# A change to a kernel

A Trainium2 kernel in raw Bass. Each change is traced through the code before it is run; then its result is given, and at the end why.

## The inputs

From the reference program:

~~~python
D_MODEL = 1024
BATCH = 1
SEQ = 128
DEPTH = 2
DEC_BATCH = 1
DEC_SEQ = 256
PAST_LEN = 128
GRID_W = 64
A_WIDTH = D_MODEL // 4
B_WIDTH = D_MODEL // 4
C_WIDTH = D_MODEL // 2
MIX_WIDTH = A_WIDTH + B_WIDTH + C_WIDTH
N_HEADS_ATTN = 8
HEAD_DIM = C_WIDTH // N_HEADS_ATTN
POOL_WINDOWS = (2, 4, 8, 16)
N_POOL_GROUPS = 4
POOL_GROUP_C = B_WIDTH // N_POOL_GROUPS
NA_ROWS_MAX = 8
NA_COLS = 16
NA_QB = NA_COLS
NA_KB = 2 * NA_COLS
PEER_HEADS = 8
PEER_KEYS = 128
PEER_EXPERTS = PEER_KEYS * PEER_KEYS
PEER_TOPK = 16
PEER_QDIM = 256
PEER_HALF = PEER_QDIM // 2
PEER_CHUNK = 128
IN_COLS = 3 * A_WIDTH + B_WIDTH + 3 * C_WIDTH
IN_SPLITS = [A_WIDTH, 2 * A_WIDTH, 3 * A_WIDTH, 3 * A_WIDTH + B_WIDTH,
             3 * A_WIDTH + B_WIDTH + C_WIDTH, 3 * A_WIDTH + B_WIDTH + 2 * C_WIDTH]
N_MOD = 6
EPS = 1e-6
NEG_INF = -1e30
kernel_name = 'hybrid_conv_pool_natten_peer_diffusion_step'
_drawn_inputs = setup_inputs
def setup_inputs(seed: int = 0) -> dict:
    key = jax.random.key(seed)
    ks = jax.random.split(key, 21)
    nrm = jax.random.normal
    f32 = jnp.float32
    D = D_MODEL
    return {
        'x_prompt': nrm(ks[0], (BATCH, SEQ, D), f32),
        'x_sample': nrm(ks[1], (DEC_BATCH, DEC_SEQ, D), f32),
        'c': nrm(ks[2], (DEC_BATCH, D), f32),
        'cache_k': nrm(ks[3], (DEC_BATCH, DEPTH, N_HEADS_ATTN, PAST_LEN, HEAD_DIM), f32),
        'cache_v': nrm(ks[4], (DEC_BATCH, DEPTH, N_HEADS_ATTN, PAST_LEN, HEAD_DIM), f32),
        'c_ctx': nrm(ks[5], (D,), f32),
        'norm1_g': 1.0 + 0.1 * nrm(ks[6], (DEPTH, D), f32),
        'norm2_g': 1.0 + 0.1 * nrm(ks[7], (DEPTH, D), f32),
        'w_ada': nrm(ks[8], (DEPTH, D, N_MOD * D), f32) * (0.5 * D ** -0.5),
        'b_ada': 0.02 * nrm(ks[9], (DEPTH, N_MOD * D), f32),
        'w_in': nrm(ks[10], (DEPTH, D, IN_COLS), f32) * D ** -0.5,
        'conv_w': nrm(ks[11], (DEPTH, 3, A_WIDTH), f32) * 3 ** -0.5,
        'pool_w': nrm(ks[12], (DEPTH, N_POOL_GROUPS, POOL_GROUP_C, POOL_GROUP_C), f32) * POOL_GROUP_C ** -0.5,
        'pool_scale': 1.0 + 0.1 * nrm(ks[13], (DEPTH, B_WIDTH), f32),
        'rpb': 0.1 * nrm(ks[14], (DEPTH, N_HEADS_ATTN, 2 * NA_ROWS_MAX - 1, 2 * NA_COLS - 1), f32),
        'w_out': nrm(ks[15], (DEPTH, MIX_WIDTH, D), f32) * MIX_WIDTH ** -0.5,
        'peer_wq': nrm(ks[16], (DEPTH, D, PEER_HEADS * PEER_QDIM), f32) * D ** -0.5,
        'peer_subkeys': nrm(ks[17], (DEPTH, PEER_HEADS, 2, PEER_KEYS, PEER_HALF), f32) * PEER_HALF ** -0.5,
        'peer_u': nrm(ks[18], (DEPTH, PEER_EXPERTS, D), f32) * D ** -0.5,
        'peer_v': nrm(ks[19], (DEPTH, PEER_EXPERTS, D), f32) * 0.5,
        'final_g': 1.0 + 0.1 * nrm(ks[20], (D,), f32),
    }
def setup_inputs(seed=0):
    import zlib
    import numpy as np
    out = dict(_drawn_inputs(seed))
    spreads = {}
    factors = {'rpb': 7.575}
    for name, (base, spread) in spreads.items():
        noise = np.random.default_rng([zlib.crc32(name.encode()), seed]).standard_normal(out[name].shape)
        drawn = base * np.exp(spread * noise) if base else spread * noise
        out[name] = __import__('jax').numpy.asarray(drawn.astype(out[name].dtype))
    for name, factor in factors.items():
        out[name] = (out[name] * factor).astype(out[name].dtype)
    return out
~~~

## The kernel

This version passes the check below. Parts that the changes do not touch are left out, as marked.

~~~python
from contextlib import ExitStack
import numpy as np
import concourse.bass as bass
from concourse import mybir
F32 = mybir.dt.float32
F32R = mybir.dt.float32r
U32 = mybir.dt.uint32
BF16 = mybir.dt.bfloat16
ALU = mybir.AluOpType
ACT = mybir.ActivationFunctionType
AX = mybir.AxisListType
P = 128
D = 1024
KC = D // P
DEPTH = 2
TCTX, TLAT = 128, 256
T = TCTX + TLAT
TB = T // P
SEGS = ((0, TCTX), (TCTX, T))
EPS = 1e-6
WCOLS = 256
AW = D // 4
CW = D // 2
NH, HD = 8, 64
SCALE = HD ** -0.5
# ... lines 26 to 29 left out
PAD = 8
PW = T + 4 * PAD
SEG_AT = (PAD, TCTX + 3 * PAD)
# ... lines 33 to 35 left out
G = 4
NG = NB // G
NEG = -3.0e38
ROW_ADA, ROW_G1, ROW_G2, ROW_PS, ROW_CONV, ROW_FG, NROWS = 0, 48, 56, 64, 66, 72, 80
SH1, SC1, GT1, SH2, SC2, GT2 = (KC * i for i in range(6))
C_ID, C_ONE, C_IOTA, C_RCNT = 0, 128, 256, 384
NCONST = C_RCNT + 2 * T
# ... lines 43 to 51 stand in the diff
WR = 4
AR = 4
U_PER = NB // 2
V_PER = 2 * NG
SP_OUT0, SP_WQ0 = 2 * N_IN, 2 * (N_IN + N_OUT)
# ... lines 57 to 64 stand in the diff
PIECES = 8
GATE_PIECES = {0: (0, 1, 2), 1: (3, 4, 5), 2: (6, 7)}
TAIL_PIECES = {2: (3,), 3: (4,)}
ROUTE_STEPS = 16
BASE = 16512
class Signal:
    def __init__(self, nc, ctx, name, per, credit=0):
        self.sem = ctx.enter_context(nc.semaphore(name))
        self.per, self.credit = per, credit
    def at(self, l, k):
        return l * self.per + (self.credit + k)
class Chain:
    def __init__(self, eng, sig, base, per):
        self.eng, self.sem, self.base, self.per, self.n = eng, sig.sem, base, per, 0
    def then(self, ins, passed=None):
        self.n += 1
        ins.then_inc(self.sem, 1)
        self.eng.wait_ge(self.sem, self.base + self.n)
        if passed is not None:
            self.eng.sem_inc(passed.sem, 1)
    def close(self):
        assert self.n == self.per, (self.n, self.per)
def build(nc, x_t, c_t, c_rows, vecs_t, w_ada, w_mod, w_in, w_out, w_q, subkeys_t, u_t, v_t, bias_t, pool_t, ck_t, cv_t, consts,
          y_t, k_t, v_n):
    ctx = ExitStack()
    place = [BASE]
    def at(name, shape, dtype=F32, offset=None):
        size = (2 if dtype == BF16 else 4) * int(np.prod(shape[1:]))
        if offset is None:
            offset = place[0]
            place[0] += -(-size // 32) * 32
        assert offset + size <= nc.sbuf_usable_end, (name, offset + size)
        return nc.alloc_sbuf_tensor_at(name, list(shape), dtype, offset=offset)
# ... lines 98 to 102 left out
    vecs = at("vecs", [P, NROWS])
# ... lines 104 to 111 left out
    h_hi = at("h_hi", [P, KC, T], F32R)
    h_lo = at("h_lo", [P, KC, T], F32R)
    u_hi = at("u_hi", [P, 2, KC, P], F32R)
    u_lo = at("u_lo", [P, 2, KC, P], F32R)
    arena = place[0]
    branch = at("branch", [P, 6, T])
    pool_in = at("pool_in", [P, 2, PW])
    pool_s = at("pool_s", [P, 2, PW])
    pool_r = at("pool_r", [P, 2, PW])
    pool_d = at("pool_d", [P, 2, T])
    conv_u = at("conv_u", [P, 2, T])
    qT = at("qT", [P, 4, T])
    kT = at("kT", [P, 4, T])
    vN = at("vN", [P, TB, CW])
    y = at("y", [P, KC, T])
    cV = at("cV", [P, CW])
    cKT = at("cKT", [P, 4, P])
    bias = at("bias", [P, 2, NH, TLAT])
    norm_t = at("norm_t", [P, 3, T])
    pool_blk = at("pool_blk", [P, 2, P])
    mod_raw = at("mod_raw", [P, 8 * P])
    pr = at("pr", [P, 3, KEYS])
    prT = at("prT", [P, 2, 3, P])
    rcnt = at("rcnt", [P, 2, T])
    place[0] = arena
    act_h = at("act_h", [P, AR, T])
    hidden_end = place[0]
    s_sb = at("s_sb", [P, HP, NK])
    s_all = at("s_all", [P, TB - 1, HP, NK])
# ... lines 141 to 155 left out
    place[0] = hidden_end
# ... lines 157 to 167 left out
    ps = ctx.enter_context(nc.psum_tensor([P, 8, 512], F32))
# ... lines 169 to 171 left out
    ones = cst[:, C_ONE:C_ONE + P]
    iota = cst[:, C_IOTA:C_IOTA + P]
    def S(name, per, credit=0):
        return Signal(nc, ctx, name, per, credit)
# ... lines 176 to 181 left out
    vec_rdy = S("vec_rdy", 1)
    w_ld = [S(f"w_ld{i}", 16 * FILLS) for i in range(WR)]
    mix_ld = S("mix_ld", 16)
    w_used = S("w_used", W_PER[0])
    sq_rdy = S("sq_rdy", 2 * KC)
# ... lines 187 to 193 left out
    ada_evac = S("ada_evac", 2)
    ada_tr = S("ada_tr", 2)
    mods_rdy = S("mods_rdy", 2)
    mods_ch = S("mods_ch", 2)
    sh_rdy = S("sh_rdy", 3 * 4)
# ... lines 199 to 206 stand in the diff
    pad_rdy = S("pad_rdy", 1)
    poolw_ld = S("poolw_ld", 16)
# ... lines 209 to 216 stand in the diff
    nmax_rdy = S("nmax_rdy", NU)
    exp_rdy = S("exp_rdy", NU, credit=3)
    pr_rdy = S("pr_rdy", NU)
    t_mm = S("t_mm", NU)
    t_evac = S("t_evac", NU, credit=2)
    o_mm = S("o_mm", NU)
    o_evac = S("o_evac", NU, credit=1)
    xo_mm = S("xo_mm", KC)
    xo_evac = S("xo_evac", KC, credit=2)
# ... lines 226 to 251 left out
    NV = 2 * NB
# ... lines 253 to 271 left out
    block = ctx.enter_context(nc.Block())
    def seg_cols(v):
        return slice(SEGS[v][0], SEGS[v][1])
    def ada_tile(slot):
# ... lines 276 to 282 stand in the diff
    def split_source(l, M):
        return wring[:, split_tile(l, M) % WR, :, (M % 2) * P:(M % 2 + 1) * P]
    def mods_wait(eng, l, which):
        if l == 0:
            eng.wait_ge(mods_rdy.sem, which + 1)
# ... lines 288 to 308 left out
    def _(sp):
        for sig in g_st:
            sp.sem_inc(sig.sem, sig.credit)
        for sig in act_st:
            sp.sem_inc(sig.sem, sig.credit)
        sp.dma_start(cst[:], consts[:, 0:C_RCNT]).then_inc(const_ld.sem, 16)
        sp.dma_start(c_in[:], c_t).then_inc(c_ld.sem, 16)
        sp.dma_start(vec_all[:], vecs_t).then_inc(vec_ld.sem, 16)
# ... lines 317 to 328 stand in the diff
                if n < WR:
                    sp.wait_ge(vlo_rdy.sem, vlo_rdy.at(l, G * (n + 1 - WR)))
                else:
                    sp.wait_ge(w_used.sem, w_used.at(l, n + 1 - WR))
# ... lines 333 to 339 left out
            for n in range(WR):
                sp.wait_ge(w_used.sem, w_used.at(l, W_PER[l] + n + 1 - WR))
# ... lines 342 to 416 left out
        for pair in range(4):
# ... lines 418 to 422 left out
    def _(pool):
        nc.gpsimd.memset(silu_c[:], 0.0).then_inc(zero_rdy.sem, 1)
        def next_modulation():
# ... lines 426 to 451 left out
            pool.sem_inc(next_mods_rdy.sem, 1)
        for l in range(DEPTH):
            pool.wait_ge(xa_evac.sem, xa_evac.at(l, 0))
            pool.sem_inc(pool_passed.sem, 1)
            pool.dma_start(rcnt[:].rearrange("p b t -> p (b t)"), consts[:, C_RCNT:]).then_inc(mix_ld.sem, 16)
            nc.gpsimd.memset(pool_in[:], 0.0).then_inc(pad_rdy.sem, 1)
            pool.dma_start(pool_blk[:], pool_t[l]).then_inc(poolw_ld.sem, 16)
# ... lines 459 to 465 stand in the diff
            pool.wait_ge(kv_st.sem, kv_st.at(l, 32))
            pool.sem_inc(pool_passed.sem, 1)
            if l == 0:
                next_modulation()
    @block.tensor
    def _(pe):
        for sig in (gq_mm, h_mm, v_mm):
            pe.sem_inc(sig.sem, sig.credit)
        def sums(N, blocks):
            for k in blocks:
                pe.wait_ge(sq_rdy.sem, N * KC + (k + 1))
                last = nc.tensor.matmul(ps[:, 5, 0:T], ones, h[:, k], start=(k == 0), stop=(k == KC - 1))
                if k == KC - 1:
                    last.then_inc(sum_mm.sem, 1)
        pe.wait_ge(const_ld.sem, 16)
        for l in range(DEPTH):
            pe.wait_ge(silu_rdy.sem, 1)
            sums(2 * l, range(KC))
            def tile_in(n):
                pe.wait_ge(w_ld[n % WR].sem, w_ld[n % WR].at(l, 16 * (n // WR + 1)))
                return wring[:, n % WR]
            def modulation(n, t, banks):
                tile_in(n)
                w = ada_tile(n % WR)
                cols, half = divmod(t, 2)
                out = slice((cols % 4) * P, (cols % 4 + 1) * P)
                for k in range(KC // 2):
                    for j in range(4):
                        last = nc.tensor.matmul(ps[32 * j:32 * j + 32, banks[cols // 4], out],
                                                silu_c[:, half * (KC // 2) + k], w[:, k, j * P:(j + 1) * P],
                                                start=(half == 0 and k == 0),
                                                stop=(half == 1 and k == KC // 2 - 1))
                last.then_inc(w_used.sem, 1)
            def modulation_turned(part_, banks):
                pe.wait_ge(ada_evac.sem, ada_evac.at(l, part_ + 1))
                for i, bank in enumerate(banks):
                    for k in range(4):
                        at_ = (4 * i + k) * P
                        last = nc.tensor.transpose(ps[:, bank, k * P:(k + 1) * P], mod_raw[:, at_:at_ + P], ident)
                last.then_inc(ada_tr.sem, 1)
            if l == 0:
                for n in range(N_ADA1):
                    modulation(n, n, (6,))
# ... lines 509 to 535 stand in the diff
                    for k in range(KC):
                        for i, (hx, w) in enumerate(((h_lo, u_hi), (h_hi, u_hi), (h_hi, u_lo))):
# ... lines 538 to 554 stand in the diff
                q = qT[rows, head // 2, q_cols]
                pe.wait_ge(exp_rdy.sem, exp_rdy.at(l, n - 2))
                bank = s_bank(n)
# ... lines 558 to 566 left out
            scores(0)
            scores(1)
# ... lines 569 to 578 stand in the diff
                    pe.wait_ge(t_evac.sem, t_evac.at(l, n - 1))
                    for k in range(blocks):
                        last = nc.tensor.transpose(ps[:, 2 + n % 2, k * P:(k + 1) * P],
                                                   pr[:, n % 3, k * P:(k + 1) * P], ident)
                    last.then_inc(t_mm.sem, 1)
                if n >= 1:
                    m = n - 1
                    head, b, blocks, _ = unit(m)
                    pair = slice((head // 2) * P, (head // 2 + 1) * P)
                    values = [vN[:, 0, pair]] if b == 0 else [vN[:, 1, pair], vN[:, 2, pair], cV[:, pair]]
                    pe.wait_ge(t_evac.sem, t_evac.at(l, m + 1))
                    pe.wait_ge(o_evac.sem, o_evac.at(l, m))
# ... lines 591 to 594 left out
            pe.wait_ge(o_evac.sem, o_evac.at(l, NU))
            column_blocks(SP_OUT0, KC, xo_mm, xo_evac, 1,
                          after=lambda m: sums(2 * l + 1, [m - 2] if m >= 2 else []))
# ... lines 598 to 600 left out
            def route_scores(tb):
                for n in range(4):
# ... lines 603 to 610 left out
                    if tb == TB - 1 and n % 2:
                        pe.wait_ge(sc_mm.sem, sc_mm.at(l, 4 * tb + n + 1))
                        pe.sem_inc(w_used.sem, 1)
# ... lines 614 to 646 left out
            def unit_step(i, n, last_units):
# ... lines 648 to 650 left out
                pe.wait_ge(vlo_rdy.sem, M + (1 + vlo_rdy.credit))
# ... lines 652 to 655 left out
                for tb in range(TB):
                    cols = slice(tb * P, (tb + 1) * P)
# ... lines 658 to 664 left out
            pe.sem_inc(pe_passed.sem, 1)
# ... lines 666 to 675 left out
        sums(2 * DEPTH, range(KC))
    @block.scalar
    def _(act):
        for sig in (pj_evac, exp_rdy, t_evac, o_evac, pq_evac, s_next, gq_evac, gelu_rdy):
            act.sem_inc(sig.sem, sig.credit)
        def squares(x_in, l, rise, blocks=range(KC)):
            for k in blocks:
                act.wait_ge(x_in.sem, x_in.at(l, rise + k + 1))
                nc.scalar.activation(h[:, k], x[:, k], ACT.Square).then_inc(sq_rdy.sem, 1)
        def root(N):
            act.wait_ge(var_rdy.sem, N + 1)
            nc.scalar.activation(norm_t[:, 1], norm_t[:, 0], ACT.Sqrt).then_inc(std_rdy.sem, 1)
        def high(l, i, src, pair):
            blocks = slice(2 * pair, 2 * pair + 2)
            nc.scalar.copy(h_hi[:, blocks], src[:, blocks]).then_inc(sh_rdy.sem, 1)
        def columns_high(l, M):
            n = split_tile(l, M)
            act.wait_ge(w_ld[n % WR].sem, w_ld[n % WR].at(l, 16 * (n // WR + 1)))
            nc.scalar.copy(u_hi[:, M % 2], split_source(l, M)).then_inc(ch_rdy.sem, 1)
        def norm(N, l, which):
            if which is not None:
                mods_wait(act, l, which)
            for pair in range(4):
                k = 2 * pair
                act.wait_ge(xn_rdy.sem, N * 4 + (pair + 1))
                if which is None:
                    last = nc.scalar.activation(h[:, k], h[:, k], ACT.Copy, scale=vecs[:, ROW_FG + k:ROW_FG + k + 1])
                else:
                    shift = (SH1, SH2)[which]
                    for v in range(2):
                        last = nc.scalar.activation(h[:, k, seg_cols(v)], h[:, k, seg_cols(v)], ACT.Identity,
                                                    scale=gs[l][:, which, k, v:v + 1],
                                                    bias=mods[l][:, shift + k, v:v + 1])
                last.then_inc(h_rdy.sem, 1)
                if which is not None:
                    act.wait_ge(h_rdy.sem, N * 4 + (pair + 1))
                    act.wait_ge(hv_rdy.sem, N * 4 + (pair + 1))
# ... lines 713 to 717 left out
        for l in range(DEPTH):
# ... lines 719 to 721 left out
            nc.scalar.copy(vecs[:], vec_all[:, l]).then_inc(vec_rdy.sem, 1)
            root(2 * l)
            if l == 0:
                act.wait_ge(w_used.sem, w_used.at(l, N_ADA1))
                nc.scalar.copy(mod_raw[:, 0:4 * P], ps[:, 6]).then_inc(ada_evac.sem, 1)
# ... lines 727 to 775 stand in the diff
                    act.wait_ge(t_mm.sem, t_mm.at(l, m + 1))
                    if m >= 2:
                        act.wait_ge(o_mm.sem, o_mm.at(l, m - 1))
                    nc.scalar.copy(prT[:, m % 2].rearrange("p k q -> p (k q)")[:, 0:cols],
                                   ps[:, 2 + m % 2, 0:cols]).then_inc(t_evac.sem, 1)
                if n >= 2:
                    m = n - 2
                    head, _, _, q_cols = unit(m)
                    rows = slice((head % 2) * HD, (head % 2 + 1) * HD)
# ... lines 785 to 793 stand in the diff
                squares(xo_evac, l, 0, (m,))
            root(2 * l + 1)
            norm(2 * l + 1, l, 1)
            act.wait_ge(kv_st.sem, kv_st.at(l, 32))
            for m in range(HP):
                act.wait_ge(pq_mm.sem, pq_mm.at(l, m + 1))
                nc.scalar.copy(pq[:, m], ps[:, m % 2, 0:T]).then_inc(pq_evac.sem, 1)
                if m < HP - 2:
                    columns_high(l, SP_WQ0 + 2 + m)
            for tb in range(TB):
                to = s_sb if tb == 0 else s_all[:, tb - 1]
# ... lines 805 to 808 left out
            def hidden_step(jb, s, split=True, gelu=True):
                J = l * NB + (jb * 8 + s)
                if gelu:
                    p = (s - 1) % AR
                    act.wait_ge(h_mm.sem, J + h_mm.credit)
# ... lines 814 to 816 left out
                if split:
# ... lines 818 to 820 left out
                    act.wait_ge(h_mm.sem, J + h_mm.credit)
# ... lines 822 to 825 left out
            def last_gelu(jb):
                act.wait_ge(h_mm.sem, l * NB + (jb * 8 + h_mm.credit))
                act.wait_ge(act_st[AR - 1].sem, act_st[AR - 1].at(l, 0) + (jb * (8 // AR) - 1) * 16)
                nc.scalar.activation(act_h[:, AR - 1], ps[:, 7, 0:T], ACT.Gelu_apprx_tanh).then_inc(gelu_rdy.sem, 1)
# ... lines 830 to 886 left out
    def _(dve):
        for sig in (xo_evac, vlo_rdy, xa_evac):
            dve.sem_inc(sig.sem, sig.credit)
        V = nc.vector
        def norm(N, which, before=None):
# ... lines 892 to 932 left out
        for l in range(DEPTH):
            def modulation(which, banks, scale, gain):
                dve.wait_ge(ada_tr.sem, ada_tr.at(l, which + 1))
                dve.wait_ge(vec_rdy.sem, vec_rdy.at(l, 1))
                ch = Chain(dve, mods_ch, mods_ch.at(l, which), 1)
                for i, bank in enumerate(banks):
                    rows = slice(16 * (which + i), 16 * (which + i + 1))
                    last = V.tensor_tensor(mods[0][:, rows], ps[:, bank].rearrange("p (j v) -> p j v", v=32)[:, :, 0:2],
                                           vecs[:, rows].unsqueeze(2).to_broadcast([P, 16, 2]), ALU.add)
                ch.then(last)
                ch.close()
                V.scalar_tensor_tensor(gs[0][:, which], mods[0][:, scale:scale + KC], 1.0,
                                       vecs[:, gain:gain + KC].unsqueeze(2).to_broadcast([P, KC, 2]),
# ... lines 946 to 952 stand in the diff
                dve.wait_ge(ch_rdy.sem, ch_rdy.at(l, M + 1))
                V.tensor_tensor(u_lo[:, M % 2], split_source(l, M), u_hi[:, M % 2].bitcast(F32), ALU.subtract) \
                    .then_inc(cl_rdy.sem, 1)
            def ahead():
                if l == 0:
                    modulation(0, (6,), SC1, ROW_G1)
                columns_low(0)
                columns_low(1)
# ... lines 961 to 1018 stand in the diff
                    head, b, _, _ = unit(n)
                    keys = P if b == 0 else KEYS
                    dve.wait_ge(s_mm.sem, s_mm.at(l, n + 1))
# ... lines 1022 to 1037 stand in the diff
                    dve.wait_ge(exp_rdy.sem, exp_rdy.at(l, m + 1))
# ... lines 1039 to 1045 stand in the diff
                add_gated(l, GT1, k % 2, k, xo_evac)
                columns_low(SP_OUT0 + 2 + k)
            norm(2 * l + 1, 1)
            for pair in range(4):
# ... lines 1050 to 1061 left out
            with dve.Fori(0, TB) as tb:
# ... lines 1063 to 1066 left out
                dve.sem_inc(dve_passed.sem, 1)
# ... lines 1068 to 1268 left out
def column_tiles(w, n):
    return w.reshape(DEPTH, KC, P, -1, n).transpose(0, 3, 2, 1, 4).reshape(DEPTH, -1, P, KC * n)
def laid_out(x_prompt, x_sample, c, cache_k, cache_v, c_ctx, norm1_g, norm2_g, w_ada, b_ada, w_in, conv_w, pool_w,
             pool_scale, rpb, w_out, peer_wq, peer_subkeys, peer_u, peer_v, final_g):
    x_t = np.concatenate([x_prompt[0], x_sample[0]]).T.reshape(KC, P, T).transpose(1, 0, 2)
    c_t = np.stack([c_ctx, c[0]]).reshape(2, KC, P).transpose(2, 0, 1)
    rows = [np.concatenate([b_ada[l], norm1_g[l], norm2_g[l], pool_scale[l], conv_w[l].reshape(-1), final_g])
            for l in range(DEPTH)]
    vecs_t = np.stack(rows).reshape(DEPTH, NROWS, P).transpose(2, 0, 1)
    ada = w_ada[0].reshape(2, KC // 2, P, 12, 512).transpose(3, 0, 2, 1, 4).reshape(24, P, -1)
    mod = w_ada[1].reshape(D, N_MOD, 2, P).transpose(1, 3, 2, 0).reshape(N_MOD, P, -1)
    c_rows = np.stack([c_ctx, c[0]]).reshape(1, 2 * D)
# ... lines 1281 to 1284 left out
    for g in range(4):
        half = slice((g % 2) * 64, (g % 2) * 64 + 64)
# ... lines 1287 to 1293 stand in the diff
OUTS = [("y_t", (P, KC, T)), ("k_t", (DEPTH, P, 4, TCTX)), ("v_n", (DEPTH, TCTX, CW))]
def kernel(**inputs):
# ... lines 1296 to 1315 left out
~~~

## The check

Each version is built for the chip and then run in the instruction-level simulator with its race detector on. The run must end, and the outputs must be finite and agree with the reference within bounds. A version can fail by a data race, a semaphore race, a deadlock, NaN or inf, wrong values, a read of memory that it has not written, or a refusal by the build. The simulator fills memory that was never written with NaN and refuses most reads of bytes that still belong to an earlier tile.

## Change 1, to the kernel above

~~~diff
--- before.py
+++ after.py
@@ -43,9 +43,17 @@
 N_ADA1, N_ADA2, N_IN, N_OUT, N_WQ = 8, 16, 10, 4, 8
 N_MOD = 24
 MOD_UNIT = 32
-W_IN0 = (N_ADA1, 0)
-W_ADA2 = (W_IN0[0] + N_IN, None)
-W_OUT0 = (W_ADA2[0] + N_ADA2, N_IN)
+IN_TILES = (4, 5, 6, 7, 8, 9, 3, 0, 1, 2)
+FILL = (6, 7, 0, 1, 4, 5, 2, 3)
+N_QK, N_V = 8, 2 * TB
+N_FIRST = N_QK + N_V
+SP_FILL = N_QK + 4
+ADA_BEHIND = (3, 3, 3, 3, 2, 2, 0, 0, 0, 0)
+W_IN = (tuple(N_ADA1 + i + sum(ADA_BEHIND[:i]) for i in range(N_IN)), tuple(range(N_IN)))
+W_ADA2 = tuple(W_IN[0][i] + 1 + a for i in range(N_IN) for a in range(ADA_BEHIND[i]))
+ADA_AFTER = {1: (0, 1, 2), 3: (3, 4, 5), 5: (6, 7, 8), 7: (9, 10, 11), 8: (12,), 9: (13,), 11: (14,), 12: (15,)}
+PAIRS = ((0, 1, 2, 3), (2, 1, 0, 3), (0, 1, 2, 3))
+W_OUT0 = (N_ADA1 + N_IN + N_ADA2, N_IN)
 W_WQ0 = tuple(n + N_OUT for n in W_OUT0)
 W_SK0 = tuple(n + N_WQ for n in W_WQ0)
 W_PER = tuple(n + 2 for n in W_SK0)
@@ -57,8 +65,6 @@
 N_SPLIT = SP_WQ0 + 2 * N_WQ
 assert all(n % WR == 0 for n in W_PER) and U_PER % WR == 0 and V_PER % WR == 0
 FILLS = (W_PER[0] + U_PER + V_PER) // WR
-ADA_TURN = 18
-OUT_AHEAD = 21
 TOPK_STEPS, GATE_STEPS = 24, 16
 TB_TURNS = (TOPK_STEPS + GATE_STEPS) // 8
 EXP_STEP = 16
@@ -199,8 +205,8 @@
     sl_rdy = S("sl_rdy", 3 * 4)
     ch_rdy = S("ch_rdy", N_SPLIT)
     cl_rdy = S("cl_rdy", N_SPLIT)
-    pj_mm = S("pj_mm", 22)
-    pj_evac = S("pj_evac", 22, credit=2)
+    pj_mm = S("pj_mm", N_FIRST + KC)
+    pj_evac = S("pj_evac", N_FIRST + KC, credit=2)
     kv_st = S("kv_st", 32)
     cache_ld = S("cache_ld", 32)
     bias_ld = S("bias_ld", 16)
@@ -209,8 +215,9 @@
     conv_ch = S("conv_ch", 4)
     pool_ch = S("pool_ch", 6)
     pd_rdy = S("pd_rdy", 1)
-    pool_mm = S("pool_mm", 1)
-    branch_rdy = S("branch_rdy", 1)
+    pool_mm = S("pool_mm", 2)
+    pool_evac = S("pool_evac", 2)
+    branch_rdy = S("branch_rdy", 2)
     NU = 3 * NH
     s_mm = S("s_mm", NU)
     att_ch = S("att_ch", 2 * NU)
@@ -276,7 +283,7 @@
         return wring[:, slot].rearrange("p k n -> p (k n)").rearrange("p (k n) -> p k n", k=KC // 2)
     def split_tile(l, M):
         if M < SP_OUT0:
-            return W_IN0[l] + M // 2
+            return W_IN[l][M // 2]
         if M < SP_WQ0:
             return W_OUT0[l] + (M - SP_OUT0) // 2
         return W_WQ0[l] + (M - SP_WQ0) // 2
@@ -317,12 +324,16 @@
         sp.dma_start(x[:], x_t).then_inc(x_ld.sem, 16)
         for l in range(DEPTH):
             for n in range(W_PER[l]):
-                for first, count, ada in ((0, N_ADA1, 0), (W_ADA2[0], N_ADA2, N_ADA1)):
-                    if l == 0 and first <= n < first + count:
-                        tile = w_ada[n - first + ada]
-                for first, count, src in ((W_IN0[l], N_IN, w_in), (W_OUT0[l], N_OUT, w_out), (W_WQ0[l], N_WQ, w_q)):
-                    if first <= n < first + count:
-                        tile = src[l, n - first]
+                if l == 0 and n < N_ADA1:
+                    tile = w_ada[n]
+                elif l == 0 and n in W_ADA2:
+                    tile = w_ada[N_ADA1 + W_ADA2.index(n)]
+                elif n in W_IN[l]:
+                    tile = w_in[l, W_IN[l].index(n)]
+                elif n < W_WQ0[l]:
+                    tile = w_out[l, n - W_OUT0[l]]
+                elif n < W_SK0[l]:
+                    tile = w_q[l, n - W_WQ0[l]]
                 dst = wring[:, n % WR].rearrange("p k n -> p (k n)")
                 if n >= W_SK0[l]:
                     tile, dst = subkeys_t[l, n - W_SK0[l]], dst[:, 0:8 * P]
@@ -459,7 +470,7 @@
             pool.dma_start(bias[:].rearrange("p a h k -> p (a h k)"), bias_t[l]).then_inc(bias_ld.sem, 16)
             pool.dma_start(cKT[:].rearrange("p k m -> p (k m)"), ck_t[l]).then_inc(cache_ld.sem, 16)
             pool.dma_start(cV[:], cv_t[l]).then_inc(cache_ld.sem, 16)
-            pool.wait_ge(pj_evac.sem, pj_evac.at(l, 22))
+            pool.wait_ge(pj_evac.sem, pj_evac.at(l, N_FIRST))
             pool.sem_inc(pool_passed.sem, 1)
             pool.dma_start(v_n[l], vN[:, 0]).then_inc(kv_st.sem, 16)
             pool.dma_start(k_t[l], kT[:, :, 0:TCTX]).then_inc(kv_st.sem, 16)
@@ -509,27 +520,34 @@
                 modulation_turned(0, (6,))
             def columns_split(M):
                 pe.wait_ge(cl_rdy.sem, cl_rdy.at(l, M + 1))
-                if M % 2:
+                if M % 2 and not (l == 0 and M < SP_FILL):
                     pe.sem_inc(w_used.sem, 1)
             def column_blocks(first, count, mm, evac, moving, after=None):
+                order = [2 * pair + b for pair in PAIRS[moving] for b in range(2)]
                 for m in range(count):
                     columns_split(first + m)
                     pe.wait_ge(evac.sem, evac.at(l, m - 1))
-                    for k in range(KC):
-                        if m == 0 and k % 2 == 0:
-                            pe.wait_ge(sl_rdy.sem, sl_rdy.at(l, 4 * moving + k // 2 + 1))
+                    for i, k in enumerate(order):
+                        if m == 0 and i % 2 == 0:
+                            pe.wait_ge(sl_rdy.sem, sl_rdy.at(l, 4 * moving + i // 2 + 1))
                         for n, (w, hx) in enumerate(((u_hi, h_lo), (u_hi, h_hi), (u_lo, h_hi))):
                             last = nc.tensor.matmul(ps[:, m % 2, 0:T], w[:, m % 2, k], hx[:, k],
-                                                    start=(k == 0 and n == 0), stop=(k == KC - 1 and n == 2))
+                                                    start=(i == 0 and n == 0), stop=(i == KC - 1 and n == 2))
                     last.then_inc(mm.sem, 1)
                     if after is not None:
                         after(m)
-            column_blocks(0, 16, pj_mm, pj_evac, 0)
+            def ada_after(block):
+                for t in ADA_AFTER.get(block, ()) if l == 0 else ():
+                    if W_ADA2[t] - 1 in W_IN[0]:
+                        tile_in(W_ADA2[t])
+                        pe.sem_inc(w_used.sem, 1)
+                    modulation(W_ADA2[t], t, (4, 7))
+            column_blocks(0, N_QK, pj_mm, pj_evac, 0, after=ada_after)
             for n in range(2):
-                columns_split(16 + 2 * n)
-                columns_split(17 + 2 * n)
+                columns_split(N_QK + 2 * n)
+                columns_split(N_QK + 1 + 2 * n)
                 for tb in range(TB):
-                    m = 16 + n * TB + tb
+                    m = N_QK + n * TB + tb
                     cols = slice(tb * P, (tb + 1) * P)
                     out = ps[:, m % 2, 0:WCOLS].rearrange("p (b n) -> p b n", b=2)
                     pe.wait_ge(pj_evac.sem, pj_evac.at(l, m - 1))
@@ -538,17 +556,29 @@
                             last = nc.tensor.matmul(out, hx[:, k, cols], w[:, :, k],
                                                     start=(k == 0 and i == 0), stop=(k == KC - 1 and i == 2))
                     last.then_inc(pj_mm.sem, 1)
+                    ada_after(m)
             if l == 0:
                 pe.wait_ge(mods_rdy.sem, 1)
             pe.wait_ge(poolw_ld.sem, poolw_ld.at(l, 16))
-            pe.wait_ge(vec_rdy.sem, vec_rdy.at(l, 1))
-            pe.wait_ge(pd_rdy.sem, pd_rdy.at(l, 1))
-            for b, bank in enumerate((4, 7)):
-                last = nc.tensor.matmul(ps[:, bank, 0:T], pool_blk[:, b], pool_d[:, b], start=True, stop=True)
-            last.then_inc(pool_mm.sem, 1)
-            pe.wait_ge(pj_evac.sem, pj_evac.at(l, 22))
+            pe.wait_ge(pj_evac.sem, pj_evac.at(l, N_FIRST))
             pe.wait_ge(cache_ld.sem, cache_ld.at(l, 32))
-            pe.wait_ge(branch_rdy.sem, branch_rdy.at(l, 1))
+            def fill(j, third):
+                if third == 0:
+                    columns_split(SP_FILL + j)
+                    pe.wait_ge(pj_evac.sem, pj_evac.at(l, N_FIRST + j - 1))
+                    if j >= 6:
+                        pe.wait_ge(pool_evac.sem, pool_evac.at(l, j - 5))
+                for k in ((0, 1, 2), (3, 4, 5), (6, 7))[third]:
+                    for n, (w, hx) in enumerate(((u_hi, h_lo), (u_hi, h_hi), (u_lo, h_hi))):
+                        last = nc.tensor.matmul(ps[:, (4, 7)[j % 2], 0:T], w[:, j % 2, k], hx[:, k],
+                                                start=(k == 0 and n == 0), stop=(k == KC - 1 and n == 2))
+                if third == 2:
+                    last.then_inc(pj_mm.sem, 1)
+            def pool_mix(b):
+                pe.wait_ge(pd_rdy.sem, pd_rdy.at(l, 1))
+                pe.wait_ge(pj_evac.sem, pj_evac.at(l, N_FIRST + 5 + b))
+                nc.tensor.matmul(ps[:, (4, 7)[b], 0:T], pool_blk[:, b], pool_d[:, b], start=True, stop=True) \
+                    .then_inc(pool_mm.sem, 1)
             def scores(n):
                 head, b, _, q_cols = unit(n)
                 rows = slice((head % 2) * HD, (head % 2 + 1) * HD)
@@ -569,10 +599,14 @@
             for n in range(NU + 1):
                 if n + 2 < NU:
                     scores(n + 2)
-                if l == 0 and n < N_ADA2:
-                    modulation(W_ADA2[0] + n, n, (4, 7))
-                if l == 0 and n == ADA_TURN:
+                if l == 0 and n == 0:
                     modulation_turned(1, (4, 7))
+                if l == 0 and n == 1:
+                    pe.wait_ge(mods_rdy.sem, 2)
+                if n >= 1:
+                    fill(*divmod(n - 1, 3))
+                if n in (17, 20):
+                    pool_mix((17, 20).index(n))
                 if n < NU:
                     head, b, blocks, _ = unit(n)
                     pe.wait_ge(pr_rdy.sem, pr_rdy.at(l, n + 1))
@@ -727,49 +761,47 @@
             columns_high(l, 0)
             columns_high(l, 1)
             norm(2 * l, l, 0)
-            for m in range(22):
+            for m in range(N_FIRST):
                 act.wait_ge(pj_mm.sem, pj_mm.at(l, m + 1))
                 src = ps[:, m % 2, 0:T]
+                if m < 4:
+                    last = nc.scalar.activation(qT[:, m], src, ACT.Copy, scale=SCALE)
+                elif m < N_QK:
+                    last = nc.scalar.copy(kT[:, m - 4], src)
+                else:
+                    n, tb = divmod(m - N_QK, TB)
+                    last = nc.scalar.copy(vN[:, tb, n * WCOLS:(n + 1) * WCOLS], ps[:, m % 2, 0:WCOLS])
+                last.then_inc(pj_evac.sem, 1)
+                if m < N_QK:
+                    columns_high(l, m + 2)
+                if m in (N_QK + TB - 1, N_FIRST - 1):
+                    M = SP_FILL - 2 if m < N_FIRST - 1 else SP_FILL
+                    columns_high(l, M)
+                    columns_high(l, M + 1)
+            def fill_evac(j):
+                act.wait_ge(pj_mm.sem, pj_mm.at(l, N_FIRST + j + 1))
+                m, src = FILL[j], ps[:, (4, 7)[j % 2], 0:T]
                 if m < 6:
                     last = nc.scalar.copy(branch[:, m], src)
-                elif m < 8:
+                else:
                     if m == 6:
                         act.wait_ge(pad_rdy.sem, pad_rdy.at(l, 1))
                     for v in range(2):
                         w = SEGS[v][1] - SEGS[v][0]
                         last = nc.scalar.copy(pool_in[:, m - 6, SEG_AT[v]:SEG_AT[v] + w], src[:, seg_cols(v)])
-                elif m < 12:
-                    last = nc.scalar.activation(qT[:, m - 8], src, ACT.Copy, scale=SCALE)
-                elif m < 16:
-                    last = nc.scalar.copy(kT[:, m - 12], src)
-                else:
-                    n, tb = divmod(m - 16, TB)
-                    last = nc.scalar.copy(vN[:, tb, n * WCOLS:(n + 1) * WCOLS], ps[:, m % 2, 0:WCOLS])
                 last.then_inc(pj_evac.sem, 1)
-                if m < 16:
-                    columns_high(l, m + 2)
-                if m == 18:
-                    columns_high(l, 18)
-                    columns_high(l, 19)
+            if l == 0:
+                act.wait_ge(w_used.sem, w_used.at(l, W_ADA2[-1] + 1))
+                for i, bank in enumerate((4, 7)):
+                    last = nc.scalar.copy(mod_raw[:, i * 4 * P:(i + 1) * 4 * P], ps[:, bank])
+                last.then_inc(ada_evac.sem, 1)
             for n in range(NU + 2):
-                if n == 0:
-                    act.wait_ge(branch_rdy.sem, branch_rdy.at(l, 1))
-                    high(l, 1, y, 0)
-                    high(l, 1, y, 1)
-                if n == OUT_AHEAD:
-                    columns_high(l, SP_OUT0)
-                    columns_high(l, SP_OUT0 + 1)
                 if n < NU:
                     keys = P if unit(n)[1] == 0 else KEYS
                     act.wait_ge(nmax_rdy.sem, nmax_rdy.at(l, n + 1))
                     nc.scalar.activation(pr[:, n % 3, 0:keys], ps[:, s_bank(n), 0:keys], ACT.Exp,
                                          bias=stat[:, n % 3, 1:2], accum_out=stat[:, n % 3, 2:3]) \
                         .then_inc(exp_rdy.sem, 1)
-                if l == 0 and n == ADA_TURN:
-                    act.wait_ge(w_used.sem, w_used.at(l, W_ADA2[0] + N_ADA2))
-                    for i, bank in enumerate((4, 7)):
-                        last = nc.scalar.copy(mod_raw[:, i * 4 * P:(i + 1) * 4 * P], ps[:, bank])
-                    last.then_inc(ada_evac.sem, 1)
                 if 1 <= n <= NU:
                     m = n - 1
                     cols = unit(m)[2] * P
@@ -785,9 +817,23 @@
                     act.wait_ge(o_mm.sem, o_mm.at(l, m + 1))
                     nc.scalar.copy(y[rows, 4 + head // 2, q_cols], ps[rows, 5, 0:P]) \
                         .then_inc(o_evac.sem, 1)
-                if n in (NU // 2 + 1, NU + 1):
+                if n >= 3 and n % 3 == 0:
+                    fill_evac(n // 3 - 1)
+                if n >= 5 and n % 3 == 2 and n // 3 <= 6:
+                    columns_high(l, SP_FILL + 1 + n // 3)
+                if n == NU // 2 + 1:
                     act.wait_ge(o_evac.sem, o_evac.at(l, n - 1))
-                    high(l, 1, y, 2 if n < NU else 3)
+                    high(l, 1, y, 2)
+                if n == NU - 2:
+                    columns_high(l, SP_OUT0)
+                    act.wait_ge(branch_rdy.sem, branch_rdy.at(l, 1))
+                    high(l, 1, y, 1)
+                if n == NU + 1:
+                    columns_high(l, SP_OUT0 + 1)
+                    act.wait_ge(branch_rdy.sem, branch_rdy.at(l, 2))
+                    high(l, 1, y, 0)
+                    act.wait_ge(o_evac.sem, o_evac.at(l, NU))
+                    high(l, 1, y, 3)
             for m in range(KC):
                 act.wait_ge(xo_mm.sem, xo_mm.at(l, m + 1))
                 columns_high(l, SP_OUT0 + 2 + m)
@@ -946,7 +992,7 @@
                                        ALU.add, ALU.mult).then_inc(mods_rdy.sem, 1)
             def low(i, src, pair):
                 blocks = slice(2 * pair, 2 * pair + 2)
-                dve.wait_ge(sh_rdy.sem, sh_rdy.at(l, 4 * i + pair + 1))
+                dve.wait_ge(sh_rdy.sem, sh_rdy.at(l, 4 * i + PAIRS[i].index(pair) + 1))
                 V.tensor_tensor(h_lo[:, blocks], src[:, blocks], h_hi[:, blocks].bitcast(F32), ALU.subtract) \
                     .then_inc(sl_rdy.sem, 1)
             def columns_low(M):
@@ -961,58 +1007,68 @@
             norm(2 * l, 0, before=ahead)
             for pair in range(4):
                 low(0, h, pair)
-            for M in range(2, 10):
+            for M in range(2, SP_FILL + 2):
                 columns_low(M)
-            dve.wait_ge(pj_evac.sem, pj_evac.at(l, 6))
-            ch = Chain(dve, conv_ch, conv_ch.at(l, 0), 4)
-            ch.then(V.tensor_tensor(conv_u[:], branch[:, 4:6], branch[:, 0:2], ALU.mult))
-            columns_low(10)
             def tap(w, b):
                 return vecs[:, ROW_CONV + 2 * w + b:ROW_CONV + 2 * w + b + 1]
-            for b in range(2):
-                last = V.tensor_scalar(y[:, b], conv_u[:, b], tap(1, b), None, ALU.mult)
-            ch.then(last)
-            columns_low(11)
-            for w, to, of in ((0, 1, 0), (2, 0, 1)):
-                for b in range(2):
-                    for lo, hi in SEGS:
-                        n = hi - lo - 1
-                        out = y[:, b, lo + to:lo + to + n]
-                        last = V.scalar_tensor_tensor(out, conv_u[:, b, lo + of:lo + of + n], tap(w, b), out,
-                                                      ALU.mult, ALU.add)
-                ch.then(last)
-                columns_low(12 if w == 0 else 13)
-            ch.close()
-            V.tensor_tensor(y[:, 0:2], y[:, 0:2], branch[:, 2:4], ALU.mult)
-            dve.wait_ge(pj_evac.sem, pj_evac.at(l, 8))
-            ch = Chain(dve, pool_ch, pool_ch.at(l, 0), 6)
-            ch.then(V.tensor_tensor(pool_s[:, :, 1:PW], pool_in[:, :, 0:PW - 1], pool_in[:, :, 1:PW], ALU.add))
-            columns_low(14)
-            ch.then(V.tensor_tensor(pool_r[:, :, 2:PW - 1], pool_s[:, :, 1:PW - 2], pool_s[:, :, 3:PW], ALU.add))
-            columns_low(15)
-            ch.then(V.tensor_tensor(pool_s[:, 1, 4:PW - 3], pool_r[:, 1, 2:PW - 5], pool_r[:, 1, 6:PW - 1], ALU.add))
-            ch.then(V.tensor_tensor(pool_r[64:P, 1, 8:PW - 7], pool_s[64:P, 1, 4:PW - 11], pool_s[64:P, 1, 12:PW - 3],
-                                    ALU.add))
-            columns_low(16)
-            ch.then(V.tensor_copy(pool_s[64:P, :, PAD:PW - PAD], pool_r[64:P, :, PAD:PW - PAD]))
-            dve.wait_ge(mix_ld.sem, mix_ld.at(l, 16))
-            for v, (lo, hi) in enumerate(SEGS):
-                cols = slice(SEG_AT[v], SEG_AT[v] + hi - lo)
-                last = V.tensor_tensor(pool_d[:, :, lo:hi], pool_s[:, :, cols], rcnt[:, :, lo:hi], ALU.mult)
-            ch.then(last)
-            ch.close()
-            columns_low(17)
-            for v, (lo, hi) in enumerate(SEGS):
-                cols = slice(SEG_AT[v], SEG_AT[v] + hi - lo)
-                last = V.tensor_tensor(pool_d[:, :, lo:hi], pool_d[:, :, lo:hi], pool_in[:, :, cols], ALU.subtract)
-            last.then_inc(pd_rdy.sem, 1)
-            columns_low(18)
-            columns_low(19)
-            dve.wait_ge(pool_mm.sem, pool_mm.at(l, 1))
-            for b, bank in enumerate((4, 7)):
-                last = V.tensor_scalar(y[:, 2 + b], ps[:, bank, 0:T], vecs[:, ROW_PS + b:ROW_PS + b + 1], None,
-                                       ALU.mult)
-            last.then_inc(branch_rdy.sem, 1)
+            pool_c = Chain(dve, pool_ch, pool_ch.at(l, 0), 6)
+            conv_c = Chain(dve, conv_ch, conv_ch.at(l, 0), 4)
+            def branch_step(n):
+                if n == 7:
+                    dve.wait_ge(pj_evac.sem, pj_evac.at(l, N_FIRST + 2))
+                    pool_c.then(V.tensor_tensor(pool_s[:, :, 1:PW], pool_in[:, :, 0:PW - 1], pool_in[:, :, 1:PW],
+                                                ALU.add))
+                if n == 8:
+                    pool_c.then(V.tensor_tensor(pool_r[:, :, 2:PW - 1], pool_s[:, :, 1:PW - 2], pool_s[:, :, 3:PW],
+                                                ALU.add))
+                if n == 10:
+                    pool_c.then(V.tensor_tensor(pool_s[:, 1, 4:PW - 3], pool_r[:, 1, 2:PW - 5], pool_r[:, 1, 6:PW - 1],
+                                                ALU.add))
+                    pool_c.then(V.tensor_tensor(pool_r[64:P, 1, 8:PW - 7], pool_s[64:P, 1, 4:PW - 11],
+                                                pool_s[64:P, 1, 12:PW - 3], ALU.add))
+                if n == 11:
+                    pool_c.then(V.tensor_copy(pool_s[64:P, :, PAD:PW - PAD], pool_r[64:P, :, PAD:PW - PAD]))
+                    dve.wait_ge(mix_ld.sem, mix_ld.at(l, 16))
+                    for v, (lo, hi) in enumerate(SEGS):
+                        cols = slice(SEG_AT[v], SEG_AT[v] + hi - lo)
+                        last = V.tensor_tensor(pool_d[:, :, lo:hi], pool_s[:, :, cols], rcnt[:, :, lo:hi], ALU.mult)
+                    pool_c.then(last)
+                    pool_c.close()
+                if n == 13:
+                    for v, (lo, hi) in enumerate(SEGS):
+                        cols = slice(SEG_AT[v], SEG_AT[v] + hi - lo)
+                        last = V.tensor_tensor(pool_d[:, :, lo:hi], pool_d[:, :, lo:hi], pool_in[:, :, cols],
+                                               ALU.subtract)
+                    last.then_inc(pd_rdy.sem, 1)
+                if n in (17, 20):
+                    b = (17, 20).index(n)
+                    dve.wait_ge(pool_mm.sem, pool_mm.at(l, b + 1))
+                    last = V.tensor_scalar(y[:, 2 + b], ps[:, (4, 7)[b], 0:T], vecs[:, ROW_PS + b:ROW_PS + b + 1], None,
+                                           ALU.mult)
+                    last.then_inc(pool_evac.sem, 1)
+                    if b == 1:
+                        dve.wait_ge(pool_evac.sem, pool_evac.at(l, 2))
+                        dve.sem_inc(branch_rdy.sem, 1)
+                if n == 19:
+                    dve.wait_ge(pj_evac.sem, pj_evac.at(l, N_FIRST + 6))
+                    conv_c.then(V.tensor_tensor(conv_u[:], branch[:, 4:6], branch[:, 0:2], ALU.mult))
+                if n == 21:
+                    for b in range(2):
+                        last = V.tensor_scalar(y[:, b], conv_u[:, b], tap(1, b), None, ALU.mult)
+                    conv_c.then(last)
+                if n in (22, 23):
+                    w, to, of = ((0, 1, 0), (2, 0, 1))[n - 22]
+                    for b in range(2):
+                        for lo, hi in SEGS:
+                            size = hi - lo - 1
+                            out = y[:, b, lo + to:lo + to + size]
+                            last = V.scalar_tensor_tensor(out, conv_u[:, b, lo + of:lo + of + size], tap(w, b), out,
+                                                          ALU.mult, ALU.add)
+                    conv_c.then(last)
+                if n == 24:
+                    conv_c.close()
+                    dve.wait_ge(pj_evac.sem, pj_evac.at(l, N_FIRST + KC))
+                    V.tensor_tensor(y[:, 0:2], y[:, 0:2], branch[:, 2:4], ALU.mult).then_inc(branch_rdy.sem, 1)
             ch = Chain(dve, att_ch, att_ch.at(l, 0), 2 * NU)
             for n in range(NU + 1):
                 if n < NU:
@@ -1022,16 +1078,8 @@
                     ch.then(V.reduce_max(stat[:, n % 3, 0:1], ps[:, s_bank(n), 0:keys], AX.X))
                     V.tensor_scalar(stat[:, n % 3, 1:2], stat[:, n % 3, 0:1], -1.0, None, ALU.mult) \
                         .then_inc(nmax_rdy.sem, 1)
-                if l == 0 and n == ADA_TURN + 2:
+                if l == 0 and n == 0:
                     modulation(1, (4, 7), SC2, ROW_G2)
-                if n == 2:
-                    low(1, y, 0)
-                    low(1, y, 1)
-                if n == NU // 2 + 2:
-                    low(1, y, 2)
-                if n == OUT_AHEAD:
-                    columns_low(SP_OUT0)
-                    columns_low(SP_OUT0 + 1)
                 if n >= 1:
                     m = n - 1
                     keys = P if unit(m)[1] == 0 else KEYS
@@ -1039,7 +1087,18 @@
                     ch.then(V.reciprocal(stat[:, m % 3, 3:4], stat[:, m % 3, 2:3]))
                     V.tensor_scalar(pr[:, m % 3, 0:keys], pr[:, m % 3, 0:keys], stat[:, m % 3, 3:4], None,
                                     ALU.mult).then_inc(pr_rdy.sem, 1)
+                branch_step(n)
+                if n >= 6 and n % 3 == 0 and n <= 21:
+                    columns_low(SP_FILL + n // 3)
+                if n == NU // 2 + 2:
+                    low(1, y, 2)
+                if n == NU - 2:
+                    columns_low(SP_OUT0)
+                if n == NU - 1:
+                    low(1, y, 1)
             ch.close()
+            columns_low(SP_OUT0 + 1)
+            low(1, y, 0)
             low(1, y, 3)
             for k in range(KC):
                 dve.wait_ge(xo_mm.sem, xo_mm.at(l, k + 1))
@@ -1287,7 +1346,7 @@
         pool_t[:, half, g // 2, half] = pool_w[:, g]
     ck_t = cache_k[0].transpose(0, 1, 3, 2).reshape(DEPTH, 4, P, P).transpose(0, 2, 1, 3).reshape(DEPTH, P, CW)
     cv_t = cache_v[0].transpose(0, 2, 1, 3).reshape(DEPTH, P, CW)
-    return [x_t, c_t, c_rows, vecs_t, ada, mod, column_tiles(w_in, WCOLS), column_tiles(w_out, WCOLS),
+    return [x_t, c_t, c_rows, vecs_t, ada, mod, column_tiles(w_in, WCOLS)[:, list(IN_TILES)], column_tiles(w_out, WCOLS),
             column_tiles(peer_wq, WCOLS), sk, u_t, v_t, bias_layout(rpb), pool_t, ck_t, cv_t, constants()]
 NAMES = ["x_t", "c_t", "c_rows", "vecs_t", "w_ada", "w_mod", "w_in", "w_out", "w_q", "subkeys_t", "u_t", "v_t", "bias_t", "pool_t",
          "ck_t", "cv_t", "consts"]
~~~

### Trace

1. The diff, hunk by hunk:
   - Constants: new tables IN_TILES, FILL, W_IN, W_ADA2, ADA_AFTER and PAIRS; `SP_FILL` = 12, `N_FIRST` = 14. ADA_TURN and OUT_AHEAD go.
   - Semaphores: pj_mm and pj_evac go to 22 per layer as 14 + 8; pool_mm, pool_evac and branch_rdy are 2.
   - `split_tile` and the SP loader follow the new tile order in the 4-slot wring.
   - Pool: the kv store waits for 14 evacuations.
   - PE: ada tiles go between projection blocks (banks 4, 7). `fill` runs 8 conv and pool projections in thirds inside attention (banks 4, 7). `pool_mix` is split in two.
   - ACT: 14 evacuations, then mod_raw, then `fill_evac` in the loop. The `high` copies of y into h_hi move.
   - DVE: `branch_step(n)` in the loop; `low` is indexed through PAIRS.
   - Host: w_in tiles are permuted.

2. Tile tables. The running sums give W_IN[0] = 8, 12, 16, 20, 24, 27, 30, 31, 32, 33. W_ADA2 = 9–11, 13–15, 17–19, 21–23, 25, 26, 28, 29. Together these cover 8..33 once each, and W_OUT0[0] = 34. The host order (4..9, 3, 0, 1, 2) gives q, k, v, then pool, then conv tiles 0, 1, 2. FILL = (6, 7, 0, 1, 4, 5, 2, 3) would need the fourth and fifth conv pairs in the order 0, 2, 1. Is conv permuted wrongly? Conv rows are blocks 0–1, 2–3, 4–5, from tiles 0, 1, 2. Fill j=4,5 uses SP_FILL+4, so W_IN index 8, so source tile 1, columns 256–511: blocks 2, 3. FILL names them 4, 5. The host list `(4, 5, 6, 7, 8, 9, 3, 0, 1, 2)` therefore puts block 2, 3 data in `branch[:, 4:6]`. The product is `branch[:, 4:6]*branch[:, 0:2]`, then the gate by `branch[:, 2:4]`. Whether that exchange is wrong depends on the reference's split, and IN_TILES loads tile 1 before tile 2, while the previous kernel copied block m to `branch[:, m]` from source tile m // 2. So conv input and gate are exchanged relative to the passing kernel: a values fault, finite.

3. Ring progress on layer 0. Tile 12 (M=2, 3) needs w_used ≥ 9, which comes from the sem_inc in `ada_after(1)`; block 1 needs only cl_rdy 2 and the pj_evac credit, so no cycle. Tile 24 needs 21, given in `ada_after(7)`; block 7 needs evacuations 0..5 and M=7, whose `columns_high` follows m=5. Tile 30 needs 27, from the tile 26 modulation after block 9. `mod_raw` waits for 30, reached by modulation 29 after block 12. No deadlock here.

4. Could the w_used increments be mixed? `ada_after(3)` does `tile_in(13)` then `pe.sem_inc(w_used.sem, 1)`. Tile 13 loading shows only w_used ≥ 10. Modulations 10 and 11 raise the semaphore on matmul completion. Block 3 waits for `pj_evac.at(l, 2)` = 4, two real evacuations, so only blocks 0 and 1 are known finished, and both precede modulations 9..11 in the queue. The Trainium skill (PSUM) states that a sequencer instruction waits only for dispatch of earlier engine work, not completion. So the SP waits for 11 and 12 could be met by this increment while modulation 11 still reads slot 3. This is a possible semaphore race, if the detector holds a sequencer increment unordered with earlier matmul completions.

5. u_hi and u_lo slots in attention. ACT `columns_high(14)` at n=5 follows `fill_evac(0)` at n=3; M=19 at n=20 follows `fill_evac(5)` at n=18; M=20 at n=22 follows `fill_evac(6)` at n=21; M=21 at n=25 follows `fill_evac(7)` at n=24. DVE `columns_low(14)` comes at n=6 and PE uses it at n=7. Slots are closed by the evacuations.

6. Banks 4 and 7. PE waits `mods_rdy` 2 at n=1 before fill 0, after DVE read the turned modulation. fill(6) waits `pool_evac.at(l, 1)`, and pool_mix(0) waits for fill 4's evacuation: `at(l, N_FIRST + 5)` less the credit is written as 14+5 real evacuations, which is fills 0..4. Closed.

7. What do the fills read, and does it stay alive? The lines are `((u_hi, h_lo), (u_hi, h_hi), (u_lo, h_hi))` with `hx[:, k]`, k = 0..7, for every j up to 7, that is PE iterations n = 1..24. h_hi and h_lo hold layer norm 1's output there. Each is one buffer, `at("h_hi", [P, KC, T], F32R)`.

8. Who writes them during that time? In ACT, `if n == NU // 2 + 1` is n=13: `high(l, 1, y, 2)` copies y blocks 4, 5 into `h_hi[:, 4:6]`. DVE at n=14 runs `low(1, y, 2)` into `h_lo[:, 4:6]`. At n=22 ACT runs `high(l, 1, y, 1)` over blocks 2, 3, and DVE `low(1, y, 1)` at 23. In the earlier version all projections had ended before these copies; now fill 4 (n = 13, 14, 15) and fills 5..7 still lie ahead.

9. Does a wait hold the copy back? Its only wait is `o_evac.at(l, 12)`, ACT's own progress. `fill(4, 1)` at PE n=14 reads k = 3, 4, 5. Before it PE waits for `exp_rdy.at(l, 14)`: exps 0..13, and exp 13 precedes the copy in ACT's iteration 13. At n=13 PE waits for t_evac of unit 12 and an o_evac of unit 11 or earlier, both issued by ACT before `high`. Nothing orders the copy against the read in either direction: ACT does not wait for the fill's pj_mm until `fill_evac(4)` at n=15. So ACT's write of `h_hi[:, 4:6]` and PE's read for k = 4, 5 are unordered.

10. Fills 5..7 then read attention output in blocks 4, 5 in place of the normalised input on any likely schedule, so conv branches would also be wrong. Fill 7 at n = 22, 23 meets the copy of pair 1 in the same way. The values remain finite.

11. First reads of new data: pool_in is zeroed (`pad_rdy` waited at m == 6), and FILL starts with 6 and 7, so DVE at n=7 has both. branch is complete before use: 14+6 and 14+8, with the credit counted in `at`. No unwritten read.

12. Weighing. Step 9 is an unordered write and read of h_hi, present on every schedule; the wrong values of steps 2 and 10 would show only at the final comparison. Step 4 is earlier in the run but depends on how sequencer increments are ordered with matmul completions. The forecast is a data race on h_hi (and h_lo) between the fills and the y copies, with the semaphore race as the next candidate.

Verdict before the run: it fails with a data race (chance of passing: 4 in 100).

### Result

The version failed with a semaphore race.

~~~text
SemaphoreRace: PE (I-1710) increments semaphore 112:w_used from 12 to 13 and is not ordered after SP (I-162)'s wait for it >= 11, which can be met by PE (I-1639) (incremented it to 11) and also by this update: on hardware the wait may pass after either.
~~~

## Trying a fix

Step 4 found it: PE I-1710 is the bare increment 12 to 13, SP I-162's wait for 11 counts I-1639. The increment must follow PE's own wait for all earlier counts. Steps 9 and 2 hold too, so the y copies move behind the fills and `IN_TILES` follows `FILL`.

~~~diff
--- before.py
+++ after.py
@@ -44,5 +44,5 @@
 N_MOD = 24
 MOD_UNIT = 32
-IN_TILES = (4, 5, 6, 7, 8, 9, 3, 0, 1, 2)
+IN_TILES = (4, 5, 6, 7, 8, 9, 3, 0, 2, 1)
 FILL = (6, 7, 0, 1, 4, 5, 2, 3)
 N_QK, N_V = 8, 2 * TB
@@ -540,5 +540,5 @@
                 for t in ADA_AFTER.get(block, ()) if l == 0 else ():
                     if W_ADA2[t] - 1 in W_IN[0]:
-                        tile_in(W_ADA2[t])
+                        pe.wait_ge(w_used.sem, w_used.at(l, W_ADA2[t] - 1))
                         pe.sem_inc(w_used.sem, 1)
                     modulation(W_ADA2[t], t, (4, 7))
@@ -822,16 +822,13 @@
                 if n >= 5 and n % 3 == 2 and n // 3 <= 6:
                     columns_high(l, SP_FILL + 1 + n // 3)
-                if n == NU // 2 + 1:
-                    act.wait_ge(o_evac.sem, o_evac.at(l, n - 1))
-                    high(l, 1, y, 2)
                 if n == NU - 2:
                     columns_high(l, SP_OUT0)
-                    act.wait_ge(branch_rdy.sem, branch_rdy.at(l, 1))
-                    high(l, 1, y, 1)
                 if n == NU + 1:
                     columns_high(l, SP_OUT0 + 1)
+                    act.wait_ge(o_evac.sem, o_evac.at(l, NU))
+                    high(l, 1, y, 2)
                     act.wait_ge(branch_rdy.sem, branch_rdy.at(l, 2))
+                    high(l, 1, y, 1)
                     high(l, 1, y, 0)
-                    act.wait_ge(o_evac.sem, o_evac.at(l, NU))
                     high(l, 1, y, 3)
             for m in range(KC):
@@ -1091,12 +1088,10 @@
                 if n >= 6 and n % 3 == 0 and n <= 21:
                     columns_low(SP_FILL + n // 3)
-                if n == NU // 2 + 2:
-                    low(1, y, 2)
                 if n == NU - 2:
                     columns_low(SP_OUT0)
-                if n == NU - 1:
-                    low(1, y, 1)
             ch.close()
             columns_low(SP_OUT0 + 1)
+            low(1, y, 2)
+            low(1, y, 1)
             low(1, y, 0)
             low(1, y, 3)
~~~

The new waits count exactly the increments that PE issued before each bare one, 8, 12, 16, 20, 24 and 27, so they can be met and order it behind the completions. The copies of y follow `fill_evac(7)`, and both engines keep the order 2, 1, 0, 3, so no cycle of waits is expected. The remaining risk is another unordered pair that rests on lines left out, which seems less likely than a pass. Chance of passing: 77 in 100.

The patched version passed the check.

The run bears out the cure: PE's own wait precedes every bare increment in `ada_after`, and no other race showed; the patched version was not run on a chip. It gives up the copies of `y` pairs 2 and 1 during attention; a second `h_hi` and `h_lo` buffer could keep them if SBUF has room, which the printed lines do not show. That move and the `IN_TILES` order were not tested alone, though the final values agree with the new order. PE's own wait is one way and not the only one: behind a wait for the load of tile 15, the increment from 12 to 13 would follow the SP's waits for 11 and 12, and that is safe too.

## Why change 1 failed

The rule is the Trainium skill's PSUM page: a sequencer instruction waits for dispatch, not completion. So I-1710 was ordered neither after I-1639 nor after SP I-162's wait. On a chip, tile 14 could overwrite weights still being read. Between I-1639 and I-1710 stand 64 matmuls (16+24+24), as many as TensorE's queue holds. For tile 15 only 48 (24+24) stand between modulation 11's increment and the bare one, fewer than the queue holds. Whether harm would follow is unclear (not run). The kernel before change 1 put no sem_inc among its modulations, and `modulation_turned`'s `ada_evac` wait followed ACT's w_used wait.

The trace in hindsight. Step 4 found the fault and its lines; step 12 lost it. It called the semaphore race one that "depends on how sequencer increments are ordered with matmul completions" and put the h_hi overlap first. Yet the PSUM page that step 4 cites settles that ordering. The fault also lies in the layer 0 projections, before the attention where step 9's overlap lies, so it was to be reported first.

Step 4 dwells on modulation 11 and slot 3; the reported wait for 11 guards slot 2, read by modulation 10. The 12 case it names is the same fault for tile 15.

The faults of steps 2 and 9 follow from the code, but no run reported them. Step 2's "fourth and fifth conv pairs" is a slip: there are three conv pairs, and `FILL` takes them in the order 0, 2, 1. The patched version has neither: its copies of `y` follow `fill_evac(7)`, and its conv tiles are loaded in the order of `FILL`.

To carry over. When releases of one ring mix sequencer `sem_inc` with increments attached to matmuls, check each `sem_inc` against each wait for a lower count: either the increments that the wait counts are proved complete before the `sem_inc`, or the wait itself is proved to have passed. If neither holds, the wait can be met by the wrong increment; rank by where in the run it is met.
